# ScalarE table warm-ups before Exp and Sqrt waits, and a shorter layer-norm sequence on VectorE

A Trainium2 kernel in raw Bass, reviewed for correctness before it was run.

## The reference

~~~python
import jax, jax.numpy as jnp
from jax import lax
import numpy as np
D_MODEL = 1024
BATCH = 1
SEQ = 256
DEPTH = 1
DEC_BATCH = 8
DEC_SEQ = 16
PAST_LEN = 128
CHUNK = 64
ATT_HEADS = 16
ATT_HEAD_DIM = 64
ATT_KV_HEADS = 4
ATT_WIDTH = ATT_HEADS * ATT_HEAD_DIM
KV_WIDTH = ATT_KV_HEADS * ATT_HEAD_DIM
IDX_HEADS = 4
IDX_DIM = 64
TOPK_MAX = 256
Q_BLOCK = 128
ROPE_THETA = 500000.0
ROPE_FRACTION = 4
SSM_D_INNER = 2 * D_MODEL
SSM_HEAD_DIM = 64
SSM_HEADS = SSM_D_INNER // SSM_HEAD_DIM
SSM_GROUPS = 4
SSM_D_STATE = 128
CONV_WIDTH = 4
CONV_DIM = SSM_D_INNER + 2 * SSM_GROUPS * SSM_D_STATE
N_BRANCHES = 2
IN_SPLITS = (ATT_WIDTH, KV_WIDTH, KV_WIDTH, IDX_HEADS * IDX_DIM, IDX_DIM, IDX_HEADS,
             SSM_D_INNER, CONV_DIM, SSM_HEADS, N_BRANCHES * D_MODEL)
IN_DIM = sum(IN_SPLITS)
PEER_HEADS = 8
PEER_NKEYS = 128
PEER_EXPERTS = PEER_NKEYS * PEER_NKEYS
PEER_QDIM = 256
PEER_TOPK = 16
PEER_BLOCK = 256
DN_ALPHA = (2.0 * DEPTH) ** 0.25
DN_BETA = (8.0 * DEPTH) ** -0.25
LN_EPS = 1e-5
RMS_EPS = 1e-5
NEG_INF = -1e30
kernel_name = "chunk_causal_dsa_ssd_peer_deepnorm_step"
def layer_norm(x, g, b):
    xf = x.astype(jnp.float32)
    mu = jnp.mean(xf, axis=-1, keepdims=True)
    var = jnp.mean(jnp.square(xf - mu), axis=-1, keepdims=True)
    return ((xf - mu) * lax.rsqrt(var + LN_EPS) * g + b).astype(x.dtype)
def partial_rope(x, pos):
    d = x.shape[-1]
    rd = d // ROPE_FRACTION
    half = rd // 2
    inv = ROPE_THETA ** (-(jnp.arange(half, dtype=jnp.float32) * 2.0) / rd)
    ang = pos.astype(jnp.float32)[:, None] * inv[None, :]
    cos = jnp.cos(ang)[:, None, :]
    sin = jnp.sin(ang)[:, None, :]
    xf = x.astype(jnp.float32)
    x1, x2, xp = xf[..., :half], xf[..., half:rd], xf[..., rd:]
    return jnp.concatenate([x1 * cos - x2 * sin, x2 * cos + x1 * sin, xp], axis=-1).astype(x.dtype)
def dsa_attend(q, qi, wi, q_chunk, k, v, ki, k_chunk, k_sel):
    b, nq = q.shape[0], q.shape[1]
    idx_logits = jnp.einsum('bqhd,bsd->bqhs', qi.astype(jnp.float32), ki.astype(jnp.float32))
    score = jnp.einsum('bqhs,bqh->bqs', jax.nn.relu(idx_logits), wi.astype(jnp.float32))
    admissible = k_chunk[None, :] <= q_chunk[:, None]
    score = jnp.where(admissible[None], score, NEG_INF)
    _, sel = lax.top_k(score, k_sel)
    take = jax.vmap(lambda rows, ids: rows[ids])
    kg = take(k, sel)
    vg = take(v, sel)
    valid = k_chunk[sel] <= q_chunk[None, :, None]
    qg = q.reshape(b, nq, ATT_KV_HEADS, ATT_HEADS // ATT_KV_HEADS, ATT_HEAD_DIM)
    logits = jnp.einsum('bqgrd,bqkgd->bqgrk', qg.astype(jnp.float32), kg.astype(jnp.float32)) * (ATT_HEAD_DIM ** -0.5)
    logits = jnp.where(valid[:, :, None, None, :], logits, NEG_INF)
    probs = jax.nn.softmax(logits, axis=-1)
    out = jnp.einsum('bqgrk,bqkgd->bqgrd', probs, vg.astype(jnp.float32))
    return out.reshape(b, nq, ATT_WIDTH).astype(q.dtype)
def causal_conv(xbc, prev, w, bias):
    L = xbc.shape[1]
    xpad = jnp.concatenate([prev.astype(xbc.dtype), xbc], axis=1)
    out = sum(xpad[:, j:j + L] * w[j] for j in range(CONV_WIDTH)) + bias
    return jax.nn.silu(out), xpad[:, xpad.shape[1] - (CONV_WIDTH - 1):]
def ssd(x, dt, A, Bm, Cm, init_state, chunk):
    b, L, h, p = x.shape
    g, n = Bm.shape[2], Bm.shape[3]
    r = h // g
    nc = L // chunk
    a = (dt * A).reshape(b, nc, chunk, g, r).transpose(0, 3, 4, 1, 2)
    xdt = (x * dt[..., None]).reshape(b, nc, chunk, g, r, p)
    Bc = Bm.reshape(b, nc, chunk, g, n)
    Cc = Cm.reshape(b, nc, chunk, g, n)
    a_cum = jnp.cumsum(a, axis=-1)
    seg = a_cum[..., :, None] - a_cum[..., None, :]
    tri = jnp.tril(jnp.ones((chunk, chunk), dtype=bool))
    decay_in = jnp.exp(jnp.where(tri, seg, -jnp.inf))
    cb = jnp.einsum('bclgn,bcsgn->bgcls', Cc, Bc)
    y_diag = jnp.einsum('bgcls,bgrcls,bcsgrp->bclgrp', cb, decay_in, xdt)
    decay_to_end = jnp.exp(a_cum[..., -1:] - a_cum)
    chunk_states = jnp.einsum('bcsgn,bgrcs,bcsgrp->cbgrpn', Bc, decay_to_end, xdt)
    chunk_decay = jnp.exp(a_cum[..., -1]).transpose(3, 0, 1, 2)
    def step(s, inp):
        dec, st = inp
        return s * dec[..., None, None] + st, s
    final, prev = lax.scan(step, init_state.reshape(b, g, r, p, n), (chunk_decay, chunk_states))
    y_off = jnp.einsum('bclgn,cbgrpn,bgrcl->bclgrp', Cc, prev, jnp.exp(a_cum))
    return (y_diag + y_off).reshape(b, L, h, p), final.reshape(b, h, p, n)
def ssm_branch(xbc_raw, z, dt_raw, conv_prev, ssm_prev, conv_w, conv_b, dt_bias, a_log, d_skip, norm_w):
    b, L, _ = xbc_raw.shape
    xbc, conv_new = causal_conv(xbc_raw, conv_prev, conv_w, conv_b)
    gn = SSM_GROUPS * SSM_D_STATE
    xs = xbc[..., :SSM_D_INNER].reshape(b, L, SSM_HEADS, SSM_HEAD_DIM).astype(jnp.float32)
    Bm = xbc[..., SSM_D_INNER:SSM_D_INNER + gn].reshape(b, L, SSM_GROUPS, SSM_D_STATE).astype(jnp.float32)
    Cm = xbc[..., SSM_D_INNER + gn:].reshape(b, L, SSM_GROUPS, SSM_D_STATE).astype(jnp.float32)
    dt = jax.nn.softplus(dt_raw.astype(jnp.float32) + dt_bias.astype(jnp.float32))
    A = -jnp.exp(a_log.astype(jnp.float32))
    chunk = CHUNK if L % CHUNK == 0 else L
    y, ssm_new = ssd(xs, dt, A, Bm, Cm, ssm_prev.astype(jnp.float32), chunk)
    y = y + d_skip.astype(jnp.float32)[:, None] * xs
    y = y.reshape(b, L, SSM_D_INNER) * jax.nn.silu(z.astype(jnp.float32))
    yg = y.reshape(b, L, SSM_GROUPS, SSM_D_INNER // SSM_GROUPS)
    yg = yg * lax.rsqrt(jnp.mean(jnp.square(yg), axis=-1, keepdims=True) + RMS_EPS)
    y = yg.reshape(b, L, SSM_D_INNER) * norm_w
    return y.astype(xbc_raw.dtype), conv_new, ssm_new
def token_mixer(x, pos, past, w_in, b_gate, conv_w, conv_b, dt_bias, a_log, d_skip, ssm_norm_w,
                w_attn_br, w_ssm_br, w_out):
    b, L, _ = x.shape
    proj = jnp.einsum('bld,de->ble', x, w_in)
    offs = np.cumsum(IN_SPLITS)[:-1].tolist()
    q, k, v, qi, ki, wi, z, xbc_raw, dt_raw, gate_pre = jnp.split(proj, offs, axis=-1)
    q = partial_rope(q.reshape(b, L, ATT_HEADS, ATT_HEAD_DIM), pos)
    k = partial_rope(k.reshape(b, L, ATT_KV_HEADS, ATT_HEAD_DIM), pos)
    v = v.reshape(b, L, ATT_KV_HEADS, ATT_HEAD_DIM)
    qi = partial_rope(qi.reshape(b, L, IDX_HEADS, IDX_DIM), pos)
    ki = partial_rope(ki[:, :, None, :], pos)[:, :, 0]
    if past is None:
        k_chunk = pos // CHUNK
        k_sel = min(TOPK_MAX, L // 4)
        qb = Q_BLOCK if L % Q_BLOCK == 0 else L
        nb = L // qb
        def blocks(a):
            return a.reshape((b, nb, qb) + a.shape[2:]).swapaxes(0, 1)
        attn = lax.map(lambda blk: dsa_attend(blk[0], blk[1], blk[2], blk[3] // CHUNK, k, v, ki, k_chunk, k_sel),
                       (blocks(q), blocks(qi), blocks(wi), pos.reshape(nb, qb)))
        attn = attn.swapaxes(0, 1).reshape(b, L, ATT_WIDTH)
        conv_prev = jnp.zeros((b, CONV_WIDTH - 1, CONV_DIM), x.dtype)
        ssm_prev = jnp.zeros((b, SSM_HEADS, SSM_HEAD_DIM, SSM_D_STATE), jnp.float32)
    else:
        ck, cv, cki, conv_prev, ssm_prev = past
        k_all = jnp.concatenate([ck.astype(k.dtype), k], axis=1)
        v_all = jnp.concatenate([cv.astype(v.dtype), v], axis=1)
        ki_all = jnp.concatenate([cki.astype(ki.dtype), ki], axis=1)
        n_keys = k_all.shape[1]
        k_chunk = jnp.arange(n_keys) // CHUNK
        attn = dsa_attend(q, qi, wi, pos // CHUNK, k_all, v_all, ki_all, k_chunk, min(TOPK_MAX, n_keys // 4))
    y_ssm, conv_new, ssm_new = ssm_branch(xbc_raw, z, dt_raw, conv_prev, ssm_prev, conv_w, conv_b,
                                          dt_bias, a_log, d_skip, ssm_norm_w)
    ya = jnp.einsum('ble,ed->bld', attn, w_attn_br)
    ym = jnp.einsum('ble,ed->bld', y_ssm, w_ssm_br)
    gates = jax.nn.sigmoid((gate_pre + b_gate).astype(jnp.float32)).astype(x.dtype)
    gates = gates.reshape(b, L, N_BRANCHES, D_MODEL)
    mixed = gates[:, :, 0] * ya + gates[:, :, 1] * ym
    out = jnp.einsum('bld,de->ble', mixed, w_out)
    return out, (k, v, ki, conv_new, ssm_new)
def peer(x, wq, keys1, keys2, u, v):
    b, L, d = x.shape
    t = b * L
    nb = -(-t // PEER_BLOCK)
    xf = jnp.pad(x.reshape(t, d), ((0, nb * PEER_BLOCK - t), (0, 0))).reshape(nb, PEER_BLOCK, d)
    half = PEER_QDIM // 2
    def block(xb):
        q = (xb @ wq).reshape(PEER_BLOCK, PEER_HEADS, PEER_QDIM).astype(jnp.float32)
        s1 = jnp.einsum('thd,nd->thn', q[..., :half], keys1.astype(jnp.float32))
        s2 = jnp.einsum('thd,nd->thn', q[..., half:], keys2.astype(jnp.float32))
        v1, i1 = lax.top_k(s1, PEER_TOPK)
        v2, i2 = lax.top_k(s2, PEER_TOPK)
        cand = (v1[..., :, None] + v2[..., None, :]).reshape(PEER_BLOCK, PEER_HEADS, PEER_TOPK * PEER_TOPK)
        cidx = (i1[..., :, None] * PEER_NKEYS + i2[..., None, :]).reshape(PEER_BLOCK, PEER_HEADS, PEER_TOPK * PEER_TOPK)
        top_s, top_i = lax.top_k(cand, PEER_TOPK)
        expert = jnp.take_along_axis(cidx, top_i, axis=-1)
        gate = jax.nn.softmax(top_s, axis=-1)
        ug = u[expert]
        vg = v[expert]
        act = jax.nn.gelu(jnp.einsum('td,thkd->thk', xb, ug).astype(jnp.float32), approximate=False)
        return jnp.einsum('thk,thkd->td', (gate * act).astype(xb.dtype), vg)
    out = lax.map(block, xf).reshape(nb * PEER_BLOCK, d)[:t]
    return out.reshape(b, L, d)
def trunk_layer(x, pos, past, lw):
    (w_in, b_gate, conv_w, conv_b, dt_bias, a_log, d_skip, ssm_norm_w, w_attn_br, w_ssm_br, w_out,
     ln1_g, ln1_b, peer_wq, peer_keys1, peer_keys2, peer_u, peer_v, ln2_g, ln2_b) = lw
    mix, state = token_mixer(x, pos, past, w_in, b_gate, conv_w, conv_b, dt_bias, a_log, d_skip,
                             ssm_norm_w, w_attn_br, w_ssm_br, w_out)
    h = layer_norm(DN_ALPHA * x + mix, ln1_g, ln1_b)
    h = layer_norm(DN_ALPHA * h + peer(h, peer_wq, peer_keys1, peer_keys2, peer_u, peer_v), ln2_g, ln2_b)
    return h, state
def setup_inputs(seed: int = 0) -> dict:
    key = jax.random.key(seed)
    ks = jax.random.split(key, 32)
    f32 = jnp.float32
    def nrm(k, shape, scale):
        return jax.random.normal(k, shape, f32) * scale
    dt0 = jnp.exp(jax.random.uniform(ks[10], (DEPTH, SSM_HEADS), f32, float(np.log(1e-3)), float(np.log(1e-1))))
    return {
        "x_prompt": nrm(ks[0], (BATCH, SEQ, D_MODEL), 1.0),
        "x_sample": nrm(ks[1], (DEC_BATCH, DEC_SEQ, D_MODEL), 1.0),
        "cache_k": nrm(ks[2], (DEPTH, DEC_BATCH, PAST_LEN, ATT_KV_HEADS, ATT_HEAD_DIM), 1.0),
        "cache_v": nrm(ks[3], (DEPTH, DEC_BATCH, PAST_LEN, ATT_KV_HEADS, ATT_HEAD_DIM), 1.0),
        "cache_kidx": nrm(ks[4], (DEPTH, DEC_BATCH, PAST_LEN, IDX_DIM), 1.0),
        "state_conv": nrm(ks[5], (DEPTH, DEC_BATCH, CONV_WIDTH - 1, CONV_DIM), 1.0),
        "state_ssm": nrm(ks[6], (DEPTH, DEC_BATCH, SSM_HEADS, SSM_HEAD_DIM, SSM_D_STATE), 0.5),
        "w_in": nrm(ks[7], (DEPTH, D_MODEL, IN_DIM), D_MODEL ** -0.5),
        "b_gate": nrm(ks[8], (DEPTH, N_BRANCHES * D_MODEL), 0.02),
        "conv_w": nrm(ks[9], (DEPTH, CONV_WIDTH, CONV_DIM), CONV_WIDTH ** -0.5),
        "conv_b": nrm(ks[11], (DEPTH, CONV_DIM), 0.02),
        "dt_bias": dt0 + jnp.log(-jnp.expm1(-dt0)),
        "a_log": jnp.log(jax.random.uniform(ks[12], (DEPTH, SSM_HEADS), f32, 1.0, 16.0)),
        "d_skip": 1.0 + nrm(ks[13], (DEPTH, SSM_HEADS), 0.02),
        "ssm_norm_w": 1.0 + nrm(ks[14], (DEPTH, SSM_D_INNER), 0.02),
        "w_attn_br": nrm(ks[15], (DEPTH, ATT_WIDTH, D_MODEL), ATT_WIDTH ** -0.5),
        "w_ssm_br": nrm(ks[16], (DEPTH, SSM_D_INNER, D_MODEL), SSM_D_INNER ** -0.5),
        "w_out": nrm(ks[17], (DEPTH, D_MODEL, D_MODEL), DN_BETA * D_MODEL ** -0.5),
        "ln1_g": 1.0 + nrm(ks[18], (DEPTH, D_MODEL), 0.02),
        "ln1_b": nrm(ks[19], (DEPTH, D_MODEL), 0.02),
        "peer_wq": nrm(ks[20], (DEPTH, D_MODEL, PEER_HEADS * PEER_QDIM), D_MODEL ** -0.5),
        "peer_keys1": nrm(ks[21], (DEPTH, PEER_NKEYS, PEER_QDIM // 2), (PEER_QDIM // 2) ** -0.5),
        "peer_keys2": nrm(ks[22], (DEPTH, PEER_NKEYS, PEER_QDIM // 2), (PEER_QDIM // 2) ** -0.5),
        "peer_u": nrm(ks[23], (DEPTH, PEER_EXPERTS, D_MODEL), D_MODEL ** -0.5),
        "peer_v": nrm(ks[24], (DEPTH, PEER_EXPERTS, D_MODEL), DN_BETA),
        "ln2_g": 1.0 + nrm(ks[25], (DEPTH, D_MODEL), 0.02),
        "ln2_b": nrm(ks[26], (DEPTH, D_MODEL), 0.02),
    }
def reference(x_prompt, x_sample, cache_k, cache_v, cache_kidx, state_conv, state_ssm,
              w_in, b_gate, conv_w, conv_b, dt_bias, a_log, d_skip, ssm_norm_w,
              w_attn_br, w_ssm_br, w_out, ln1_g, ln1_b,
              peer_wq, peer_keys1, peer_keys2, peer_u, peer_v, ln2_g, ln2_b):
    pos_p = jnp.arange(x_prompt.shape[1])
    pos_s = cache_k.shape[2] + jnp.arange(x_sample.shape[1])
    hp, hs = x_prompt, x_sample
    new_p, new_s = [], []
    for l in range(DEPTH):
        lw = (w_in[l], b_gate[l], conv_w[l], conv_b[l], dt_bias[l], a_log[l], d_skip[l], ssm_norm_w[l],
              w_attn_br[l], w_ssm_br[l], w_out[l], ln1_g[l], ln1_b[l],
              peer_wq[l], peer_keys1[l], peer_keys2[l], peer_u[l], peer_v[l], ln2_g[l], ln2_b[l])
        hp, sp = trunk_layer(hp, pos_p, None, lw)
        hs, ss = trunk_layer(hs, pos_s, (cache_k[l], cache_v[l], cache_kidx[l], state_conv[l], state_ssm[l]), lw)
        new_p.append(sp)
        new_s.append(ss)
    def stack(lst, i):
        return jnp.stack([e[i] for e in lst], axis=0)
    p_k, p_v, p_kidx, p_conv, p_ssm = stack(new_p, 0), stack(new_p, 1), stack(new_p, 2), stack(new_p, 3), stack(new_p, 4)
    s_k, s_v, s_kidx, s_conv, s_ssm = stack(new_s, 0), stack(new_s, 1), stack(new_s, 2), stack(new_s, 3), stack(new_s, 4)
    return (hp, hs, p_k, p_v, p_kidx, p_conv, p_ssm, s_k, s_v, s_kidx, s_conv, s_ssm)
_drawn_inputs = setup_inputs
def setup_inputs(seed=0):
    import zlib
    import numpy as np
    out = dict(_drawn_inputs(seed))
    spreads = {}
    factors = {'b_gate': 4.625, 'd_skip': 3.157, 'ssm_norm_w': 2.809, 'ln2_g': 2.793, 'ln2_b': 2.803}
    for name, (base, spread) in spreads.items():
        noise = np.random.default_rng([zlib.crc32(name.encode()), seed]).standard_normal(out[name].shape)
        drawn = base * np.exp(spread * noise) if base else spread * noise
        out[name] = __import__('jax').numpy.asarray(drawn.astype(out[name].dtype))
    for name, factor in factors.items():
        out[name] = (out[name] * factor).astype(out[name].dtype)
    return out
~~~

## The kernel before

This version passed the check below.

Parts that the change does not touch are left out, as marked.

~~~python
from contextlib import ExitStack, contextmanager
import numpy as np
import concourse.bass as bass
from concourse import mybir
from concourse.alu_op_type import AluOpType as ALU
ACT = mybir.ActivationFunctionType
F32 = mybir.dt.float32
U32 = mybir.dt.uint32
AX_X = mybir.AxisListType.X
ds = bass.ds
P = 128
D = 1024
KC = D // P
TILES = 3
TOK = TILES * P
SEQ, DEC_B, DEC_S, PAST = 256, 8, 16, 128
HEADS, HD, KVH, REP = 16, 64, 4, 4
IH = 4
CHUNK = 64
TOPK_P, TOPK_S = 64, 36
DI, SH, G, N = 2048, 32, 4, 128
CONV, CW = 3072, 4
CC = CONV // P
PH, NK, PTOP = 8, 128, 16
ALPHA = 2.0 ** 0.25
EPS = 1e-5
NEG = -1e30
GONE = -3e38
LOG_SCALE = HD ** -0.5
O_K, O_V, O_QI, O_KI, O_WI = 1024, 1280, 1536, 1792, 1856
O_Z = 1860
O_XBC = O_Z + DI
O_DT = O_XBC + CONV
O_GATE = O_DT + SH
SEG = DEC_S + CW - 1
ROWS = DEC_B * (CW - 1) + CW + 1
VR, SR = 4, 2
WB = 2
RING = 3
SLOTS = RING * WB
BLOCKS = PH * PTOP // WB
TOTAL = TILES * BLOCKS
TICKS = TOTAL + 2
PARTS = 4
PART = BLOCKS // PARTS
DIAGS = 4
EARLY, CONVS, HALF = 2, CC // 4, KC // 2
LATE = 8
STATES, SOON = 8, 6
FILLS = 8
FILL_AT = dict(dt=(2,), keys=(1,), item1=(1,), item2=(1, 0))
TICKS_AT = dict(dt=(0,), z=(1, 0), gates=(1, 0), xbt=(2,), y=(2, 1), late=(2, 1), last=(2,))
LN2_AT = {2 * BLOCKS + 12: 0, 2 * BLOCKS + 24: 1}
TILE = (2, 0, 1)
def const_table():
# ... lines 56 to 85 left out
    parts["iota"] = np.broadcast_to(np.arange(PTOP), (P, PTOP))
    parts["eps"] = np.full((P, 1), EPS)
    at, cols = 0, []
    where = {}
# ... lines 90 to 138 left out
def build(nc, a, out, where):
    ctx = ExitStack()
    with ctx:
        def sb(name, words, dt=F32):
            return ctx.enter_context(nc.sbuf_tensor(name, [P, words], dt))
        def sem(name):
            return ctx.enter_context(nc.semaphore(name))
# ... lines 146 to 153 left out
        blk, par, parcol, pair, cos, sin, iota = (const(k) for k in ("blk", "par", "parcol", "pair", "cos", "sin", "iota"))
        eps = const("eps")
        rowsT = sb("rowsT", CC * ROWS)[:, :].rearrange("p (c r) -> p c r", c=CC)
        normT = sb("normT", 16)
# ... lines 158 to 161 left out
        LAY, CARRY, PEER = 18688, 3656, 2 * SLOTS * D
        KEPT = TILES * D + 2 * TILES * P + 256 + P + DIAGS * WB * 64 + 512
        BIG = sb("BIG", LAY + CARRY + PEER + KEPT)
# ... lines 165 to 170 left out
        C, YD, B, Z, GX, W = take(CC * P), take(3584), take(2048), take(2048), take(2048), take(4864)
# ... lines 172 to 178 left out
        H = [take(D) for _ in range(TILES)]
# ... lines 180 to 236 left out
            q.xdtd = [take(512) for _ in range(2)]
            q.MT = [take(1024).rearrange("p (r l) -> p r l", r=8) for _ in range(2)]
            q.cbm = [take(P) for _ in range(2)]
            q.ytmp = take(512)
            if q.streams:
                q.CTm = [take(256).rearrange("p (a t) -> p a t", a=2) for _ in range(2)]
                q.Bm = [take(256).rearrange("p (a n) -> p a n", a=2) for _ in range(2)]
                q.pT = take(4096).rearrange("p (b n) -> p b n", b=DEC_B)
                q.sst = [v.rearrange("p (b n) -> p b n", b=DEC_B)
                         for v in [W[:, k * D:(k + 1) * D] for k in range(4)] + far + [take(D), take(D)]]
                assert big[0] <= zone + 13440
            else:
                assert big[0] <= LAY
        passes = [Pass(n) for n in range(TILES)]
        for q in passes:
            lay(q)
        room = [None]
        def tiny(words, dt=F32):
            r = room[0]
            v = r[0][:, r[1]:r[1] + words]
            r[1] += words
            assert r[1] <= r[0].shape[1], r[1]
            return v if dt is F32 else v.bitcast(dt)
        room[0] = [YD[:, 2048:3584], 0]
        v16 = tiny(256).rearrange("p (c k) -> p c k", c=16)
        i16 = tiny(256, U32).rearrange("p (c k) -> p c k", c=16)
        f16 = tiny(256).rearrange("p (c k) -> p c k", c=16)
        ts16 = tiny(128).rearrange("p (h k) -> p h k", h=PH)
        pos, phi = tiny(128, U32), tiny(128, U32)
        phf, e1, e2 = tiny(128), tiny(128), tiny(128)
        room[0] = [small[:, :], 0]
        s8 = tiny(8)
        dtr, dtv, dta, dtu, dtw, av = (tiny(SH) for _ in range(6))
        acs, ex = tiny(2 * SH), tiny(3 * SH)
        negA = tiny(SH)
        dec = tiny(128).rearrange("p (c b) -> p c b", c=16)
        m8 = tiny(8)
        nmx, sums, rec = tiny(8), tiny(8), tiny(8)
        ms, rstd = tiny(8), tiny(8)
        norms = [(tiny(12), tiny(2), tiny(2)) for _ in range(2)]
        dots, gl, w8 = ([tiny(WB) for _ in range(2)] for _ in range(3))
        psum = [ctx.enter_context(nc.psum_tensor(f"bank{i}", [P, 512], F32)) for i in range(8)]
        acc = psum[6:8]
        const_in, rows_in, par_in, wdt_in, bg_in = (sem(s) for s in ("const_in", "rows_in", "par_in", "wdt_in", "bg_in"))
        w_in_sem = [sem(f"wbuf{i}_loaded") for i in range(4)]
        vb_filled, vb_drained = sem("v_bank_filled"), sem("v_bank_drained")
        sb_filled, sb_drained = sem("s_bank_filled"), sem("s_bank_drained")
        dve_step = sem("dve_step")
        fill_done, fill_kept = sem("sample_fill_done"), sem("sample_fill_kept")
        conv_done, silu_done, tails_ready = sem("conv_done"), sem("silu_done"), sem("tails_ready")
        rope_done, cache_in = sem("rope_done"), sem("cache_in")
        x_in, tails_out, kv_out, x2_in, ln1_in = ([sem(f"{s}{n}") for n in range(TILES)]
                                                  for s in ("x_in", "tails_out", "kv_out", "x2_in", "ln1_in"))
        max_ready, exp_done, probs_ready = sem("max_ready"), sem("exp_done"), sem("probs_ready")
        dt_e, dt_v = sem("dt_steps_by_act"), sem("dt_steps_by_dve")
        a_ready, sum_ready, ex_ready = sem("a_ready"), sem("sums_ready"), sem("decays_ready")
        gates_ready = sem("gates_ready")
        seg_ready, seg_exp, mt_ready = sem("seg_ready"), sem("seg_exp"), sem("mt_ready")
        old_in = [sem(f"old_state{k}_in") for k in range(STATES)]
        new_ready, new_out = sem("new_state_ready"), [sem(f"new_state{k}_out") for k in range(STATES)]
        pso_out = sem("prompt_state_out")
        y_done = sem("tile_y_done")
        ms_ready, rms_root, yn_ready = sem("ms_ready"), sem("rms_root"), sem("yn_ready")
        half_used, mixed_ready = sem("weight_half_used"), sem("mixed_ready")
        ln2_in = sem("ln2_in")
        var1_ready, root1_ready, h_ready = sem("var1_ready"), sem("root1_ready"), sem("h_ready")
        keys_in, score_e, score_v = sem("keys_in"), sem("ts_shifted"), sem("ts_exp")
        idx_ready = sem("idx_ready")
        u_in = [sem(f"u_in{j}") for j in range(SLOTS)]
        v_in = [sem(f"v_in{j}") for j in range(SLOTS)]
        dot_done, gelu_done, w_ready, diag_ready, v_used = (sem(s) for s in ("dot_done", "gelu_done", "w_ready", "diag_ready", "v_used"))
        acc_full, acc_read = sem("acc_full"), sem("acc_read")
        var2_ready, root2_ready, y_out_ready, y_out = (sem(s) for s in ("var2_ready", "root2_ready", "y_out_ready", "y_out"))
        before, nv, ns = {}, 0, 0
        for q in passes:
            n, s, t = q.n, q.streams, q.t
            ssd_v = 1 + G * 4 + G * (t > 0) + G * (t < 2) + 64 * s
            ssd_s = 5 + (33 if s else 4 * (t == 1))
            for name, v, w in [("x", 0, 2), ("conv", 0, CONVS), ("rows", 3 * q.first, 0), ("dt", 0, 1), ("qkv", 0, 4),
# ... lines 316 to 843 left out
                phase("wq")
                for j in range(2):
                    product(xT, sf, sbank)
                    steps.at("wq")
                    scores((j,), vf, vbank)
                for j in range(2):
                    steps.at("late")
                    product(xT, sf, sbank)
                steps.at("late")
                steps.limit = q.n * BLOCKS + PART
                scores((2, 3), sf, sbank)
                phase("end")
                steps.at("late")
                if q.n + 1 < TILES:
                    x_to_T(passes[q.n + 1])
                for i in range(3):
                    if q.n + 1 < TILES and i < EARLY:
                        conv_tile(i)
                    steps.at("late")
            for q in passes:
                steps.limit = q.n * BLOCKS
                mixer(q)
            steps.limit = TICKS
            for _ in range(LATE):
                steps.at("last")
            places.append(steps.seen)
            steps.run(TICKS)
        @block.scalar
        def _(act):
            sf, sd = Count(sb_filled), Count(sb_drained, start=SR)
            act.sem_inc(sb_drained, SR)
            def bank():
                k = sf.n % SR
                sf.take(act)
                return psum[VR + k]
            def f(o, i, func=ACT.Copy, **kw):
                return nc.scalar.activation(o, i, func, **kw)
            def root(n, which, ready, done):
                mv, rs = norms[which][1:]
                act.wait_ge(ready, n + 1)
                f(rs[:, 0:1], mv[:, 1:2], ACT.Sqrt, bias=eps).then_inc(done, 1)
            def tick(k):
                if 1 <= k <= TOTAL:
                    act.wait_ge(w_ready, k)
                    if k > DIAGS:
                        act.wait_ge(v_used, WB * (k - DIAGS))
                    for j in range(WB):
                        last = f(diag[:, (k - 1) % DIAGS * WB + j, :], id64, scale=w8[(k - 1) % 2][:, j:j + 1])
                    last.then_inc(diag_ready, 1)
                if k < TOTAL:
                    act.wait_ge(dot_done, WB * (k + 1))
                    f(gl[k % 2], dots[k % 2], ACT.Gelu).then_inc(gelu_done, 1)
                if k in LN2_AT:
                    root(LN2_AT[k], 1, var2_ready, root2_ready)
            steps = Steps(tick, 0, tick_places)
            def kept(j):
                return (Z if j < 4 else GX)[:, j % 4 * 512:j % 4 * 512 + 512]
            def fill(k):
                k -= 1
                if 0 <= k < FILLS:
                    act.wait_ge(fill_done, k + 1)
                    f(kept(k), psum[6 + k % 2][:, :]).then_inc(fill_kept, 1)
            fills = Steps(fill, FILLS + 1, fill_places)
            def exp_scores(n, part):
                act.wait_ge(score_e, PARTS * n + part + 1)
                v = ts16[:, 2 * part:2 * part + 2, :]
                f(v, v, ACT.Exp).then_inc(score_v, 1)
            def keep_T(half):
                src = bank()
                sd.give(f(xT[:, 4 * half:4 * half + 4, :], src[:, :].rearrange("p (k s) -> p k s", k=4)))
            def conv_tile(q, i):
                src, c = bank(), slice(4 * i, 4 * i + 4)
                if q.streams:
                    for k in range(4):
                        last = f(q.xraw[:, 4 * i + k, :].rearrange("p (b s) -> p b s", b=DEC_B)[:, :, 3:SEG],
                                 src[:, k * P:(k + 1) * P].rearrange("p (b s) -> p b s", b=DEC_B))
                    sd.give(last)
                else:
                    sd.give(f(q.xraw[:, c, 3:3 + P], src[:, :].rearrange("p (c t) -> p c t", c=4)))
            def mixer(q):
                t = q.t
                step = fills.at if q.first else steps.at
                if q.first:
                    for half in range(2):
                        keep_T(half)
                    for i in range(EARLY):
                        conv_tile(q, i)
                for i in range(EARLY, CONVS):
                    conv_tile(q, i)
                    if i == CONVS - 1 and not q.first:
                        exp_scores(q.n - 1, 2)
                    step("conv")
                src = bank()
                sd.give(f(dtr, src[:, 0:SH]))
                for j in range(4):
                    src = bank()
                    sd.give(f(qkv[:, j * 512:(j + 1) * 512], src[:, :]))
                    if j == 3 and not q.first:
                        exp_scores(q.n - 1, 3)
                    step("qkv")
                def time_steps():
                    act.wait_ge(dt_v, 2 * q.n + 1)
                    if q.first:
                        f(negA, headp[:, SH:2 * SH], ACT.Exp)
                    f(dtu, dta, ACT.Exp, scale=-1.0).then_inc(dt_e, 1)
                    act.wait_ge(dt_v, 2 * q.n + 2)
                    f(dtw, dtw, ACT.Ln).then_inc(dt_e, 1)
                    act.wait_ge(conv_done, CC * (q.n + 1))
                    f(C, C, ACT.Silu).then_inc(silu_done, 1)
                def glu():
                    f(Z, Z, ACT.Silu)
                    f(GX, GX, ACT.Sigmoid).then_inc(gates_ready, 1)
                if q.first:
                    time_steps()
                else:
                    for j in range(8):
                        src = bank()
                        sd.give(f(kept(j), src[:, :]))
                        if j == 5:
                            time_steps()
                        step("z" if j < 4 else "gates")
                    sd.upto(act)
                    glu()
                step("dt")
                if t != 0:
                    for c in range(6):
                        src = bank()
                        sd.give(f(tails[0:q.nrow, c * 512:(c + 1) * 512], src[0:q.nrow, :]))
                step("tails")
                src = bank()
                sd.give(f(q.kT[0:64, 0:4, q.own], src[0:64, :].rearrange("p (v s) -> p v s", v=4)))
                src = bank()
                sd.give(f(q.kT[0:64, 4, q.own], src[0:64, 0:P]))
                if q.streams:
                    for v in range(5):
                        src = bank()
                        sd.give(f(q.kcT[:, v, :, :], src[:, :].rearrange("p (j s) -> p j s", j=4)))
                step("keys")
                def exps(v):
                    n = q.n * KVH + v
                    act.wait_ge(max_ready, n + 1)
                    for r in range(REP):
                        o = 4 * (n % 2) + r
                        row = q.lm[n % 2][:, r, 0:q.keys]
                        last = f(row, row, ACT.Exp, scale=LOG_SCALE, bias=nmx[:, o:o + 1], accum_out=sums[:, o:o + 1])
                    last.then_inc(exp_done, 1)
                def keep_probs():
                    for half in range(2):
                        src = bank()
                        if half == 0 or t > 0:
                            sd.give(f(q.PT[:, half, :, :], src[:, :].rearrange("p (r s) -> p r s", r=REP)))
                        else:
                            sd.give(f(q.PT[:, 1, 0, :], src[:, 0:P]))
                def keep_heads(v):
                    if v == 0 and t != 0:
                        act.wait_ge(tails_out[q.n], 16)
                    src = bank()
                    sd.give(f(attnT[:, 2 * v:2 * v + 2, :], src[:, 0:256].rearrange("p (r s) -> p r s", r=2)))
                for m, v in enumerate(items):
                    last_kv = m > 1
                    if v == KVH:
                        step("select")
                        step("select")
                    step("item1")
                    if last_kv:
                        keep_probs()
                    if v < KVH:
                        exps(v)
                    step("item2")
                    if last_kv:
                        keep_heads(items[m - 1])
                    step("item3")
                keep_probs()
                keep_heads(items[-1])
                if q.first:
                    glu()
                for _ in range(2):
                    step("ya")
                act.wait_ge(sum_ready, q.n + 1)
                f(ex[:, 0:2 * SH], acs, ACT.Exp)
                f(ex[:, 2 * SH:3 * SH], ex[:, 2 * SH:3 * SH], ACT.Exp).then_inc(ex_ready, 1)
                act.wait_ge(vb_filled, before[q.n, "ssd"][0])
                for c in range(5):
                    src = bank()
                    sd.give(f(xbt[:, c * 512:(c + 1) * 512], src[:, :]))
                if t == 2:
                    src = bank()
                    sd.give(f(dec.rearrange("p c b -> p (c b)"), src[:, 0:P], ACT.Exp))
                step("xbt")
                for g in range(G):
                    act.wait_ge(seg_ready, q.n * G + g + 1)
                    f(q.MT[g % 2], q.MT[g % 2], ACT.Exp).then_inc(seg_exp, 1)
                    step("seg")
                    if t == 2:
                        for c in range(4):
                            for half in range(2):
                                src = bank()
                                sd.give(f(q.pT[:, 4 * half:4 * half + 4, c * P:(c + 1) * P],
                                          src[:, :].rearrange("p (b s) -> p b s", b=4)))
                    step("y")
                if t == 1:
                    for quarter in range(4):
                        src = bank()
                        sd.give(f(pso[:, quarter * 512:(quarter + 1) * 512], src[:, :]))
                act.wait_ge(ms_ready, q.n + 1)
                f(rstd[:, 0:G], ms[:, 0:G], ACT.Sqrt, scale=1.0 / 512, bias=eps).then_inc(rms_root, 1)
                for quarter in range(4):
                    src = bank()
                    for i in range(4):
                        c = 4 * quarter + i
                        last = f(yTv[:, c, :], src[:, i * P:(i + 1) * P], scale=normT[:, c:c + 1])
                    sd.give(last)
                step("yT")
                for _ in range(2):
                    step("ym")
                for half in range(2):
                    keep_T(half)
                step("mixedT")
                for _ in range(2):
                    step("out")
                root(q.n, 0, var1_ready, root1_ready)
                for half in range(2):
                    keep_T(half)
                step("hT")
                if q.first:
                    src = bank()
                    sd.give(f(keysT, src[:, 0:256].rearrange("p (a n) -> p a n", a=2)))
                def keep_qT(quarters):
                    for quarter in quarters:
                        src = bank()
                        sd.give(f(qT[:, 4 * quarter:4 * quarter + 4, :], src[:, :].rearrange("p (c s) -> p c s", c=4)))
                def keep_qp(j):
                    src = bank()
                    sd.give(f(qp[:, j * 512:(j + 1) * 512], src[:, :]))
                act.wait_ge(h_ready, q.n + 1)
                for j in range(2):
                    keep_qp(j)
                    steps.at("wq")
                    keep_qT((j,))
                for j in range(2, 4):
                    steps.at("late")
                    keep_qp(j)
                exp_scores(q.n, 0)
                steps.at("late")
# ... lines 1088 to 1095 left out
                        keep_T(half)
                for i in range(3):
                    if q.n + 1 < TILES and i < EARLY:
                        conv_tile(passes[q.n + 1], i)
                    if i == 2:
                        exp_scores(q.n, 1)
                    steps.at("late")
            for q in passes:
                steps.limit = q.n * BLOCKS
                mixer(q)
            steps.limit = TICKS
            for i in range(LATE):
                if i in (LATE // 2 - 1, LATE - 1):
                    exp_scores(2, 2 + i // (LATE // 2))
                steps.at("last")
            places.append(list(steps.seen))
            steps.run(TICKS)
            root(2, 1, var2_ready, root2_ready)
        @block.vector
        def _(dve):
            own = Own(dve, dve_step)
            vf, vd = Count(vb_filled), Count(vb_drained, start=VR)
            dve.sem_inc(vb_drained, VR)
            tt, tsc, stt = nc.vector.tensor_tensor, nc.vector.tensor_scalar, nc.vector.scalar_tensor_tensor
            cp = nc.vector.tensor_copy
            def bank():
                k = vf.n % VR
                vf.take(dve)
                return psum[k]
            def bc(ap, shape):
                return ap.to_broadcast([P] + list(shape))
            def layer_norm(v, o, n, which, g, b, ready, done, final):
                bns, mv, rs = norms[which]
                for half in range(2):
                    own(nc.vector.bn_stats(bns[:, 6 * half:6 * half + 6], v[:, half * 512:(half + 1) * 512]))
                own.settle()
                own(nc.vector.bn_aggr(mv, bns))
                own.settle()
                dve.sem_inc(ready, 1)
                dve.wait_ge(done, n + 1)
                own(nc.vector.reciprocal(rs[:, 1:2], rs[:, 0:1]))
                own.settle()
                own(tsc(v, v, mv[:, 0:1], rs[:, 1:2], ALU.subtract, ALU.mult))
                own.settle()
                own(tt(v, v, g, ALU.mult))
                own.settle()
                tt(o, v, b, ALU.add).then_inc(final, 1)
            def add_experts(n):
                dve.wait_ge(acc_full, n + 1)
                for half in range(2):
                    c = slice(half * 512, (half + 1) * 512)
                    for i in range(2):
                        rows = slice(64 * i, 64 * i + 64)
                        own(stt(H[n][rows, c], H[n][rows, c], ALPHA, acc[i][64 * half:64 * half + 64, :], ALU.mult, ALU.add))
                own.settle()
                dve.sem_inc(acc_read, 1)
            def last_norm(n):
                dve.wait_ge(ln2_in, 32)
                layer_norm(H[n], yout[n], n, 1, ln2[:, 0, :], ln2[:, 1, :], var2_ready, root2_ready, y_out_ready)
            def tick(k):
                b = k - 2
                if b and b % BLOCKS == 0:
                    add_experts(b // BLOCKS - 1)
                if 1 <= k <= TOTAL:
                    dve.wait_ge(gelu_done, k)
                    at = (k - 1) * WB
                    tt(w8[(k - 1) % 2], gl[(k - 1) % 2], gate[:, at:at + WB], ALU.mult).then_inc(w_ready, 1)
                if k < TOTAL:
                    for j in range(WB):
                        s = k % RING * WB + j
                        dve.wait_ge(u_in[s], 16 * (k // RING + 1))
                        nc.vector.tensor_tensor_reduce(uslot[s], uslot[s], H[k // BLOCKS], 1.0, 0.0, ALU.mult,
                                                       ALU.add, dots[k % 2][:, j:j + 1]).then_inc(dot_done, 1)
                if k in LN2_AT:
                    last_norm(LN2_AT[k])
            steps = Steps(tick, 0, tick_places)
            def fir(row, res, wr):
                own(tsc(res, row[0], wr[:, 24:25], wr[:, 28:29], ALU.mult, ALU.add))
                own.settle()
                for k in range(1, CW - 1):
                    own(stt(res, row[k], wr[:, 24 + k:25 + k], res, ALU.mult, ALU.add))
                    own.settle()
                return stt(res, row[3], wr[:, 27:28], res, ALU.mult, ALU.add)
            def mixer(q):
                t = q.t
                step = fills.at if q.first else steps.at
# ... lines 1182 to 1220 left out
                def rope(o, heads):
                    v = qkv[:, o:o + heads * HD].rearrange("p (h n) -> p h n", h=heads)
                    T = [x[:, 0:heads * 8].rearrange("p (h n) -> p h n", h=heads) for x in q.rtmp]
# ... lines 1224 to 1228 left out
                    own.settle()
                    own(tt(v[:, :, 0:8], T[0], T[1], ALU.subtract))
                    own(tt(v[:, :, 8:16], T[2], T[3], ALU.add))
                    own.settle()
                rope(0, HEADS + KVH)
# ... lines 1234 to 1242 left out
                dve.wait_ge(par_in, 48)
                own(tt(dtr, dtr, headp[:, 0:SH], ALU.add))
                own.settle()
                own(tsc(dta, dtr, -1.0, None, ALU.mult))
                own.settle()
                tt(dta, dta, dtr, ALU.max).then_inc(dt_v, 1)
                dve.wait_ge(dt_e, 2 * q.n + 1)
                tsc(dtw, dtu, 1.0, None, ALU.add).then_inc(dt_v, 1)
                own(tsc(dtv, dtu, 1.0, -1.0, ALU.add, ALU.add))
                dve.wait_ge(dt_e, 2 * q.n + 2)
                own.settle()
                own(tsc(dta, dtv, 0.0, None, ALU.is_equal))
                own.settle()
                own(tt(dtv, dtv, dta, ALU.add))
                own(tt(dtw, dtw, dta, ALU.add))
                own.settle()
                own(nc.vector.reciprocal(dtv, dtv))
# ... lines 1260 to 1263 left out
                own.settle()
                own(stt(dtv, dtr, 0.0, dtv, ALU.max, ALU.add))
                if q.first:
                    own(tsc(negA, negA, -1.0, None, ALU.mult))
                own.settle()
                tt(av, dtv, negA, ALU.mult).then_inc(a_ready, 1)
# ... lines 1270 to 1283 left out
                S = q.keys
                def index_scores():
                    s, tmp = q.score[:, 0:S], q.scoret[:, 0:S]
                    for pr in range(2):
                        src = bank()
                        for r in range(2):
                            hh = 2 * pr + r
                            wi = qkv[:, O_WI + hh:O_WI + hh + 1]
                            o = s if hh == 0 else tmp
                            own(tsc(o, src[:, r * 256:r * 256 + S], 0.0, wi, ALU.max, ALU.mult), vd if r == 1 else None)
                            own.settle()
                            if hh:
                                own(tt(s, s, tmp, ALU.add))
                                own.settle()
                    own(tt(s, s, adm[:, t, 0:S], ALU.mult))
                    own.settle()
                    own(tt(s, s, nadm[:, t, 0:S], ALU.add))
                    own.settle()
                def select():
# ... lines 1303 to 1305 left out
                    while k > 0:
# ... lines 1307 to 1314 left out
                        if 8 < k <= 16:
                            step("select")
                    own(tsc(neg, s, GONE, NEG, ALU.not_equal, ALU.mult))
                    own.settle()
                first_s = before[q.n, "attention"][1] + 2 + 5 * q.streams
                def logits(v):
# ... lines 1321 to 1324 left out
                    for pr in range(2):
                        src = bank()
                        own(tt(lm[:, 2 * pr:2 * pr + 2, 0:S], src[:, :].rearrange("p (r s) -> p r s", r=2)[:, :, 0:S],
                               bc(q.negm[:, 0:S].unsqueeze(1), [2, S]), ALU.add), vd)
                    own.settle()
                    o = 4 * (n % 2)
                    own(nc.vector.tensor_reduce(nmx[:, o:o + 4], lm[:, :, 0:S], AX_X, ALU.max))
                    own.settle()
                    tsc(nmx[:, o:o + 4], nmx[:, o:o + 4], -LOG_SCALE, None, ALU.mult).then_inc(max_ready, 1)
                def normalise(v):
                    n = q.n * KVH + v
# ... lines 1336 to 1365 left out
                own.settle()
                tt(ex[:, 2 * SH:3 * SH], acs[:, SH:2 * SH], acs[:, 0:SH], ALU.subtract).then_inc(sum_ready, 1)
                dve.wait_ge(ex_ready, q.n + 1)
                dve.wait_ge(kv_out[q.n], 16 * 3)
# ... lines 1370 to 1372 left out
                def decays(g):
# ... lines 1374 to 1378 left out
                    for half in range(2):
                        src = bank()
                        for i in range(4):
                            hh = g * 8 + half * 4 + i
                            own(tsc(q.MT[k][:, half * 4 + i, :], src[:, i * P:(i + 1) * P],
                                    acs[:, hh:hh + 1], 0.0, ALU.subtract, ALU.min), vd if i == 3 else None)
                    own.settle()
                    own(tt(xdd, xd, bc(ex[:, 2 * SH + g * 8:2 * SH + g * 8 + 8].unsqueeze(2), [8, HD]), ALU.mult))
# ... lines 1387 to 1393 left out
                for g in range(G):
# ... lines 1395 to 1400 left out
                    if t == 2:
                        for c in range(4 * g, 4 * g + 4):
                            for half in range(2):
                                for i in range(2):
                                    src = bank()
                                    for b in range(2):
                                        bb = 4 * half + 2 * i + b
                                        sv = q.sst[c % STATES][:, bb, :]
                                        last = stt(sv, sv, dec[:, c, bb:bb + 1], src[:, b * P:(b + 1) * P], ALU.mult, ALU.add)
                                    own(last, vd)
                                own.settle()
# ... lines 1412 to 1418 left out
                    if t > 0:
# ... lines 1420 to 1422 left out
                        own.settle()
                        own(tt(yg, yg, q.ytmp, ALU.add))
                        own.settle()
                    src = bank()
                    own(tt(yg, yg, src[:, :], ALU.add), vd)
                    if t < 2:
                        src = bank()
# ... lines 1430 to 1432 left out
                        else:
                            s3 = st.rearrange("p (r n) -> p r n", r=8)
                            own(tt(s3, s3, bc(ex[:, SH + g * 8:SH + g * 8 + 8].unsqueeze(2), [8, HD]), ALU.mult))
                            own.settle()
                            own(tt(st, st, src[:, :], ALU.add), vd)
                    own.settle()
                    own(tt(yg, yg, Z[:, g * 512:(g + 1) * 512], ALU.mult))
                    own.settle()
                    own(nc.vector.tensor_tensor_reduce(q.ytmp, yg, yg, 1.0, 0.0, ALU.mult, ALU.add, ms[:, g:g + 1]))
                    step("y")
                own.settle()
# ... lines 1444 to 1451 left out
                for i in range(2):
# ... lines 1453 to 1456 left out
                    own.settle()
                    tt(ya[:, c], ya[:, c], g1, ALU.add).then_inc(mixed_ready, 1)
                    step("ym")
                step("mixedT")
                dve.wait_ge(x2_in[q.n], 16)
                dve.wait_ge(ln1_in[q.n], 32)
                for b in range(2):
                    src = bank()
                    c = slice(b * 512, (b + 1) * 512)
                    own(stt(H[q.n][:, c], x2[:, c], ALPHA, src[:, :], ALU.mult, ALU.add), vd)
                    step("out")
                own.settle()
# ... lines 1469 to 1490 left out
            def pick(n, part, pause):
# ... lines 1492 to 1498 left out
                for hh in heads:
                    own(tt(cand[:, hh % 2 * 256:(hh % 2 + 1) * 256].rearrange("p (i j) -> p i j", i=PTOP),
                           bc(v4[:, hh, 0, :].unsqueeze(2), [PTOP, PTOP]), bc(v4[:, hh, 1, :].unsqueeze(1), [PTOP, PTOP]),
                           ALU.add))
                own.settle()
                best_of_two([(cand[:, x % 2 * 256:(x % 2 + 1) * 256], ts16[:, x, :], pos[:, x * PTOP:(x + 1) * PTOP])
# ... lines 1505 to 1507 left out
                for a_half, (op, by, e) in enumerate(((ALU.logical_shift_right, 4, e1), (ALU.bitwise_and, 15, e2))):
                    own(tsc(phi[:, ns], pos[:, ns], by, None, op))
                    own.settle()
                    own(cp(phf[:, ns], phi[:, ns]))
# ... lines 1512 to 1517 left out
                    own.settle()
                    own(nc.vector.tensor_reduce(e[:, ns], hot, AX_X, ALU.add))
                    own.settle()
                at = slice(n * P + 32 * part, n * P + 32 * part + 32)
                own(stt(eidx[:, at], e1[:, ns], float(NK), e2[:, ns], ALU.mult, ALU.add))
                own(cp(s8[:, hs], ts16[:, hs, 0]))
                own.settle()
                dve.sem_inc(idx_ready, 1)
                own(tt(ts16[:, hs, :], ts16[:, hs, :], bc(s8[:, hs].unsqueeze(2), [2, PTOP]), ALU.subtract))
                own.settle()
                dve.sem_inc(score_e, 1)
                pause()
                dve.wait_ge(score_v, PARTS * n + part + 1)
                own(nc.vector.tensor_reduce(s8[:, hs], ts16[:, hs, :], AX_X, ALU.add))
                own.settle()
                own(nc.vector.reciprocal(s8[:, hs], s8[:, hs]))
# ... lines 1534 to 1551 left out
_INS = ['x_prompt', 'x_sample', 'cache_k', 'cache_v', 'cache_kidx', 'state_conv', 'state_ssm', 'w_in', 'b_gate', 'conv_w',
        'conv_b', 'dt_bias', 'a_log', 'd_skip', 'ssm_norm_w', 'w_attn_br', 'w_ssm_br', 'w_out', 'ln1_g', 'ln1_b',
        'peer_wq', 'peer_keys1', 'peer_keys2', 'peer_u', 'peer_v', 'ln2_g', 'ln2_b']
_OUTS = [("y_prompt", (1, SEQ, D)), ("y_sample", (DEC_B, DEC_S, D)), ("p_k", (1, 1, SEQ, KVH, HD)), ("p_v", (1, 1, SEQ, KVH, HD)),
# ... lines 1556 to 1558 left out
def kernel(**inputs):
# ... lines 1560 to 1565 left out
    for name in _INS + ["table"]:
        v = np.ascontiguousarray(table if name == "table" else inputs[name])
        arrays[f"in_{name}_dram"] = v
        a[name] = nc.dram_tensor(f"in_{name}_dram", v.shape, _mybir.dt.from_np(v.dtype), kind="ExternalInput").ap()
    for name, shape in _OUTS:
        out[name] = nc.dram_tensor(f"out_{name}_dram", shape, F32, kind="ExternalOutput").ap()
# ... lines 1572 to 1575 left out
~~~

## The change

The change hides activation-table switches. Before ScalarE waits for the input of an `Exp` or `Sqrt`, it runs the same function on the one-column `eps` constant into a scratch column `warm`, so the table is already in place when the real data arrives. It also shortens `layer_norm`. `(v - mean) * g` is computed while ScalarE takes the square root, and one fused operation then multiplies by the reciprocal root and adds `b`. This removes two dependent full-width passes from the tail of each norm.

~~~diff
--- before.py
+++ after.py
@@ -272,8 +272,9 @@
         dec = tiny(128).rearrange("p (c b) -> p c b", c=16)
         m8 = tiny(8)
         nmx, sums, rec = tiny(8), tiny(8), tiny(8)
         ms, rstd = tiny(8), tiny(8)
+        warm = tiny(1)
         norms = [(tiny(12), tiny(2), tiny(2)) for _ in range(2)]
         dots, gl, w8 = ([tiny(WB) for _ in range(2)] for _ in range(3))
         psum = [ctx.enter_context(nc.psum_tensor(f"bank{i}", [P, 512], F32)) for i in range(8)]
         acc = psum[6:8]
@@ -879,8 +880,9 @@
             def f(o, i, func=ACT.Copy, **kw):
                 return nc.scalar.activation(o, i, func, **kw)
             def root(n, which, ready, done):
                 mv, rs = norms[which][1:]
+                f(warm, eps, ACT.Sqrt)
                 act.wait_ge(ready, n + 1)
                 f(rs[:, 0:1], mv[:, 1:2], ACT.Sqrt, bias=eps).then_inc(done, 1)
             def tick(k):
                 if 1 <= k <= TOTAL:
@@ -904,8 +906,9 @@
                     act.wait_ge(fill_done, k + 1)
                     f(kept(k), psum[6 + k % 2][:, :]).then_inc(fill_kept, 1)
             fills = Steps(fill, FILLS + 1, fill_places)
             def exp_scores(n, part):
+                f(warm, eps, ACT.Exp)
                 act.wait_ge(score_e, PARTS * n + part + 1)
                 v = ts16[:, 2 * part:2 * part + 2, :]
                 f(v, v, ACT.Exp).then_inc(score_v, 1)
             def keep_T(half):
@@ -980,8 +983,9 @@
                         sd.give(f(q.kcT[:, v, :, :], src[:, :].rearrange("p (j s) -> p j s", j=4)))
                 step("keys")
                 def exps(v):
                     n = q.n * KVH + v
+                    f(warm, eps, ACT.Exp)
                     act.wait_ge(max_ready, n + 1)
                     for r in range(REP):
                         o = 4 * (n % 2) + r
                         row = q.lm[n % 2][:, r, 0:q.keys]
@@ -1044,8 +1048,9 @@
                 if t == 1:
                     for quarter in range(4):
                         src = bank()
                         sd.give(f(pso[:, quarter * 512:(quarter + 1) * 512], src[:, :]))
+                f(warm, eps, ACT.Sqrt)
                 act.wait_ge(ms_ready, q.n + 1)
                 f(rstd[:, 0:G], ms[:, 0:G], ACT.Sqrt, scale=1.0 / 512, bias=eps).then_inc(rms_root, 1)
                 for quarter in range(4):
                     src = bank()
@@ -1131,16 +1136,13 @@
                 own.settle()
                 own(nc.vector.bn_aggr(mv, bns))
                 own.settle()
                 dve.sem_inc(ready, 1)
+                own(stt(v, v, mv[:, 0:1], g, ALU.subtract, ALU.mult))
                 dve.wait_ge(done, n + 1)
                 own(nc.vector.reciprocal(rs[:, 1:2], rs[:, 0:1]))
                 own.settle()
-                own(tsc(v, v, mv[:, 0:1], rs[:, 1:2], ALU.subtract, ALU.mult))
-                own.settle()
-                own(tt(v, v, g, ALU.mult))
-                own.settle()
-                tt(o, v, b, ALU.add).then_inc(final, 1)
+                stt(o, v, rs[:, 1:2], b, ALU.mult, ALU.add).then_inc(final, 1)
             def add_experts(n):
                 dve.wait_ge(acc_full, n + 1)
                 for half in range(2):
                     c = slice(half * 512, (half + 1) * 512)
~~~

## The check

The check is the build for the chip, then a run in the instruction-level simulator with its race detector on. The run must end, and the outputs must be finite and agree with the reference within bounds. The ways it can end:

A. it passes
B. a data race: two accesses to the same memory (SBUF, PSUM or DRAM) that nothing orders, a PSUM bank conflict among them
C. a semaphore race: a wait that different increments can meet, or an increment or clear that is not ordered with a wait and can change what the wait sees
D. deadlock or hang: instructions wait on each other for ever, whether the build finds the cycle, the simulator stops, or the run times out
E. NaN or inf turns up in an output or on the way
F. wrong values: finite, but they differ from the reference by more than the check allows
G. a read of memory that was never written or still holds another tile's data, or an access out of bounds
H. the build refuses the kernel: no space, an operand or instruction that the hardware rules do not allow, or a check of the builder such as low-precision accumulation
I. the chip stops the program with an error

## The review, before the run

**Layer norm arithmetic.** Existing calls such as `stt(H..., ALPHA, acc..., ALU.mult, ALU.add)` fix the form as `(in0 op0 scalar) op1 in1`. The new pair therefore gives `(v - mean) * g`, then `* rstd + b`. That equals the old result up to rounding.

**Layer norm ordering.**
- `mv` is complete before the new `stt` reads `mv[:, 0:1]`, because `own.settle()` follows `bn_aggr`. The `bn_stats` reads of `v` were settled earlier still.
- ScalarE concurrently reads `mv[:, 1:2]` and writes `rs[:, 0:1]`. The new `stt` writes neither.
- The `stt` and the reciprocal both go through `own`, and one `own.settle()` covers both before the last `stt` reads `v` and `rs[:, 1:2]`.
- `g` is now read before `dve.wait_ge(done, n + 1)`. Its load is already covered by `dve.wait_ge(ln1_in[q.n], 32)`, or by `dve.wait_ge(ln2_in, 32)` in `last_norm`.
- `v` is overwritten earlier than before. In the second norm, `acc_full` in `add_experts` follows all dot and expert work on that tile. In the first, `final` still publishes the tile.

**Semaphore counts.** `ready`, `done` and `final` still move once per norm. The removed and added `own` calls change only the tracker of `dve_step`. The warm-ups increment nothing and wait for nothing, so no new cycle appears. `score_v`, `exp_done`, `rms_root` and both root semaphores stay on the real activations.

**Read of `eps`.** The first warm-up is in `exps` of the first pass. By then ScalarE has passed `act.wait_ge(dt_v, ...)`. VectorE signals that only after `rope`, which uses the `cos` and `sin` constants, and PE-filled banks have been taken too. The constant load is therefore ordered by transitivity. `sqrt(1e-5)` and `exp(1e-5)` are finite.

**Writes of `warm`.** Nobody reads it, so only write-after-write within ScalarE remains.
- Successive `exps` are separated by `keep_probs`, which depends on the previous item's `exp_done` through VectorE and PE.
- The RMS warm-up and the first-norm root are separated by the `yT` banks, which follow `rms_root`.
- The first-norm root and `exp_scores(n, 0)` are separated by `act.wait_ge(h_ready, ...)`.
- Parts 1 and 2 of a tile's scores are separated by several bank takes, or by ticks in the last tile. With two scalar banks, the third take implies an earlier drain after the first warm-up.
- The weakest pair is `exp_scores(2, 2)` and the root at tick 140 (`2 * BLOCKS + 12`, with `BLOCKS` = 64). After the limit rises at tick 128, four "late" places give about six ticks and three "last" places give six more. Tick 140 may then be the first one after that warm-up.
- In that tick `w_ready` 140 depends on the gelu of tick 139, before the warm-up, so no other engine need close the pair. Program order does: the Trainium skill's TensorE page calls ScalarE's queue strict FIFO. The bytes are dead in any case.

A detector that demanded a semaphore for such a pair would report it. This place deserves the least trust.

**Space.** The `small` room held 8 + 192 + 64 + 96 + 32 + 128 + 8 + 24 + 16 + 32 + 12 = 612 words, and `warm` makes 613. The width of `small` is not shown, and `assert r[1] <= r[0].shape[1]` would stop the build if it were exactly 612. The `YD` room is filled exactly to 1536, so this is a real though small risk. Views after `warm` move by four bytes, which keeps fp32 alignment.

**Operands.** `warm` and `eps` are both `[P, 1]` fp32. `Exp` without an explicit bias is already used, and the `Sqrt` warm-up has the same form. Each `stt` has one per-partition scalar and two SBUF tensors used on the same partitions.

Chances: A 78%, B 10%, C 1%, D 1%, E 1%, F 2%, G 1%, H 5%, I 1%.

Forecast: A.

## The result

The version failed with a data race.

~~~text
RaceCondition: Single-core race (core 0)
WRITE(small) without proper synchronization with prior op WRITE(small) which is Activation instruction #828, but this WRITE is only synchronized with Activation instructions through #827.
Prior Instruction I-10535 : ACT Activation out=[dt.float32@small_set+568:[[640, 128], [1, 1]]] in=[dt.float32@cst_set+2698:[[2699, 128], [1, 1]], 0, 1, 0] func=ActivationFunctionType.Exp 
Current Instruction I-10544 : ACT Activation out=[dt.float32@small_set+568:[[640, 128], [1, 1]]] in=[dt.float32@cst_set+2698:[[2699, 128], [1, 1]], 0, 1, 0] func=ActivationFunctionType.Sqrt 
~~~

## The repair

A later version passed the same check. Against the failing version:

~~~diff
--- before.py
+++ after.py
@@ -267,19 +267,18 @@
         room[0] = [small[:, :], 0]
         s8 = tiny(8)
         dtr, dtv, dta, dtu, dtw, av = (tiny(SH) for _ in range(6))
         acs, ex = tiny(2 * SH), tiny(3 * SH)
         negA = tiny(SH)
         dec = tiny(128).rearrange("p (c b) -> p c b", c=16)
         m8 = tiny(8)
         nmx, sums, rec = tiny(8), tiny(8), tiny(8)
         ms, rstd = tiny(8), tiny(8)
-        warm = tiny(1)
         norms = [(tiny(12), tiny(2), tiny(2)) for _ in range(2)]
         dots, gl, w8 = ([tiny(WB) for _ in range(2)] for _ in range(3))
         psum = [ctx.enter_context(nc.psum_tensor(f"bank{i}", [P, 512], F32)) for i in range(8)]
         acc = psum[6:8]
         const_in, rows_in, par_in, wdt_in, bg_in = (sem(s) for s in ("const_in", "rows_in", "par_in", "wdt_in", "bg_in"))
         w_in_sem = [sem(f"wbuf{i}_loaded") for i in range(4)]
         vb_filled, vb_drained = sem("v_bank_filled"), sem("v_bank_drained")
         sb_filled, sb_drained = sem("s_bank_filled"), sem("s_bank_drained")
         dve_step = sem("dve_step")
@@ -875,19 +874,18 @@
             act.sem_inc(sb_drained, SR)
             def bank():
                 k = sf.n % SR
                 sf.take(act)
                 return psum[VR + k]
             def f(o, i, func=ACT.Copy, **kw):
                 return nc.scalar.activation(o, i, func, **kw)
             def root(n, which, ready, done):
                 mv, rs = norms[which][1:]
-                f(warm, eps, ACT.Sqrt)
                 act.wait_ge(ready, n + 1)
                 f(rs[:, 0:1], mv[:, 1:2], ACT.Sqrt, bias=eps).then_inc(done, 1)
             def tick(k):
                 if 1 <= k <= TOTAL:
                     act.wait_ge(w_ready, k)
                     if k > DIAGS:
                         act.wait_ge(v_used, WB * (k - DIAGS))
                     for j in range(WB):
                         last = f(diag[:, (k - 1) % DIAGS * WB + j, :], id64, scale=w8[(k - 1) % 2][:, j:j + 1])
@@ -901,19 +899,18 @@
             def kept(j):
                 return (Z if j < 4 else GX)[:, j % 4 * 512:j % 4 * 512 + 512]
             def fill(k):
                 k -= 1
                 if 0 <= k < FILLS:
                     act.wait_ge(fill_done, k + 1)
                     f(kept(k), psum[6 + k % 2][:, :]).then_inc(fill_kept, 1)
             fills = Steps(fill, FILLS + 1, fill_places)
             def exp_scores(n, part):
-                f(warm, eps, ACT.Exp)
                 act.wait_ge(score_e, PARTS * n + part + 1)
                 v = ts16[:, 2 * part:2 * part + 2, :]
                 f(v, v, ACT.Exp).then_inc(score_v, 1)
             def keep_T(half):
                 src = bank()
                 sd.give(f(xT[:, 4 * half:4 * half + 4, :], src[:, :].rearrange("p (k s) -> p k s", k=4)))
             def conv_tile(q, i):
                 src, c = bank(), slice(4 * i, 4 * i + 4)
                 if q.streams:
@@ -978,19 +975,18 @@
                 src = bank()
                 sd.give(f(q.kT[0:64, 4, q.own], src[0:64, 0:P]))
                 if q.streams:
                     for v in range(5):
                         src = bank()
                         sd.give(f(q.kcT[:, v, :, :], src[:, :].rearrange("p (j s) -> p j s", j=4)))
                 step("keys")
                 def exps(v):
                     n = q.n * KVH + v
-                    f(warm, eps, ACT.Exp)
                     act.wait_ge(max_ready, n + 1)
                     for r in range(REP):
                         o = 4 * (n % 2) + r
                         row = q.lm[n % 2][:, r, 0:q.keys]
                         last = f(row, row, ACT.Exp, scale=LOG_SCALE, bias=nmx[:, o:o + 1], accum_out=sums[:, o:o + 1])
                     last.then_inc(exp_done, 1)
                 def keep_probs():
                     for half in range(2):
                         src = bank()
@@ -1043,19 +1039,18 @@
                             for half in range(2):
                                 src = bank()
                                 sd.give(f(q.pT[:, 4 * half:4 * half + 4, c * P:(c + 1) * P],
                                           src[:, :].rearrange("p (b s) -> p b s", b=4)))
                     step("y")
                 if t == 1:
                     for quarter in range(4):
                         src = bank()
                         sd.give(f(pso[:, quarter * 512:(quarter + 1) * 512], src[:, :]))
-                f(warm, eps, ACT.Sqrt)
                 act.wait_ge(ms_ready, q.n + 1)
                 f(rstd[:, 0:G], ms[:, 0:G], ACT.Sqrt, scale=1.0 / 512, bias=eps).then_inc(rms_root, 1)
                 for quarter in range(4):
                     src = bank()
                     for i in range(4):
                         c = 4 * quarter + i
                         last = f(yTv[:, c, :], src[:, i * P:(i + 1) * P], scale=normT[:, c:c + 1])
                     sd.give(last)
                 step("yT")
~~~

## Which parts matter

Each of these was run through the same check:

- only the part of the repair at lines 884 to 884 (from `f(warm, eps, ACT.Sqrt)`) of the failing version: passed the check
- only the part of the repair at lines 910 to 910 (from `f(warm, eps, ACT.Exp)`) of the failing version: passed the check
- only the part of the repair at lines 987 to 987 (from `f(warm, eps, ACT.Exp)`) of the failing version: failed with a data race, as before
- only the part of the repair at lines 1052 to 1052 (from `f(warm, eps, ACT.Sqrt)`) of the failing version: failed with a data race, as before

## Why

**The fault.** Two of the added warm-ups write the same column on ScalarE with nothing between them that waits for the first write to finish. They are `f(warm, eps, ACT.Exp)` in `exp_scores` and `f(warm, eps, ACT.Sqrt)` in `root`.

The tool's operands name the column. `small_set+568` is 8 + 192 + 64 + 96 + 32 + 128 + 8 + 24 + 16 words into `small`, which is where `warm = tiny(1)` lands.

**The place.** The prior write is I-10535 and the current one I-10544, nine numbers apart. One path gives exactly nine, if each wait takes one number:
- the warm-up `Exp`
- the wait on `score_e`
- the real `Exp`
- in `tick`, the wait on `w_ready` and the wait on `v_used`
- the two `diag` activations (`WB` = 2)
- the wait on `dot_done`
- the `Gelu`
- `root`'s warm-up `Sqrt`

So a tick listed in `LN2_AT` is the first tick after an `exp_scores`. With `BLOCKS` = 64 the listed ticks are 140 and 152.

If four "late" places after tick 128 run six ticks, they cover 128 to 133. At two ticks each, the first three "last" places cover 134 to 139. `exp_scores(2, 2)` then comes at `i` = 3, and tick 140 follows at once.

**Why no wait covers it.** Tick 140 waits for `w_ready` 140. VectorE raised that after `dve.wait_ge(gelu_done, k)` with k = 140, and the `Gelu` of tick 139 made that increment. That `Gelu` stands directly before the warm-up, which fits "only synchronized with Activation instructions through #827", the warm-up being #828.

The warm-up carries no increment of its own. Its completion could become known through `score_v`, which the following real `Exp` raises. VectorE waits for that only after `pause()` in `pick`, and the message shows that no wait ScalarE had passed by this point carried that completion back. `act.wait_ge(ready, n + 1)` stands after the warm-up `Sqrt` and cannot order it.

**The repair.** It deletes all four warm-ups and the column. The runs of parts decide which deletions count.
- Removing only line 884 (`root`) passes.
- Removing only line 910 (`exp_scores`) passes.
- Removing only line 987 (`exps`) or only line 1052 (the RMS root) fails as before.

Either member of the pair is therefore enough. The deletions at 987 and 1052 are not needed, and removing the allocation is tidying. The shorter layer norm is untouched by the repair and passes, so it had no part in the failure.

Deleting a member cures the conflict, since one of the two writes is gone. It also gives up that table preload. Giving `root` its own scratch column would keep both warm-ups; not run.

**Not settled.** `Steps` and `pause` are among the omitted lines, so the exact trip rests on the tick count and the instruction distance. The pair itself rests on the runs.

## On a chip

No harm is visible in the code: `warm` is never read, so either order of the two writes leaves every output the same. The race detector objects to the missing completion wait; no chip run is shown.

## The review in hindsight

The review found the pair, the tick and the missing wait: "`w_ready` 140 depends on the gelu of tick 139, before the warm-up". It then closed the case with "Program order does" and forecast A, keeping 10% for B.

The unchecked assumption was that the check takes FIFO issue on one engine as completion order. FIFO says in what order instructions leave the queue; the detector asks whether the earlier write is known to have finished.

The kernel showed the stricter convention. VectorE puts `own.settle()` between its own dependent operations. ScalarE calls `sd.upto(act)` before `glu()` rewrites `Z` and `GX`, which its own activations had just filled. The Trainium skill's VectorE page likewise says that same-engine order does not by itself make a read after a write safe.

"The bytes are dead in any case" bears on a chip's results, not on the detector. The review's own sentence, "A detector that demanded a semaphore for such a pair would report it", was the answer. The other warm-up pairs it closed by bank takes and waits drew no report in the two part runs that passed, but neither of those runs held both the `root` and the `exp_scores` warm-ups, so they do not test the pair it closed by `h_ready`.

## What to carry to other kernels

A dummy operation still writes, and a scratch target shared by several call sites makes write-after-write pairs that a race detector can report, as this one did, even when nobody reads the bytes. For each pair, find the wait that proves the first write finished; program order on one engine was not accepted here. Look hardest where interleaved work lets two call sites fall next to each other, because the nearest semaphore may cover only the instruction just before the first write.
